# A change to a kernel

A Trainium2 kernel in Tile. Each change is traced through the code before it is run; then its result is given, and at the end why.

## The inputs

From the reference program:

~~~python
D_MODEL = 1024
BATCH = 1
SEQ = 2048
DEPTH = 1
CONV_CH = 512
CONV_WIDTH = 31
N_HEADS = 8
N_KV_HEADS = 2
HEAD_DIM = 64
WINDOW = 128
ATTN_BLOCK = 128
N_GROUPS = 4
EXPERTS_PER_GROUP = 8
N_EXPERTS = N_GROUPS * EXPERTS_PER_GROUP
EXPERT_TOP_K = 2
D_FF_EXPERT = 512
MOE_BLOCK = 128
NORM_EPS = 1e-6
Q_DIM = N_HEADS * HEAD_DIM
KV_DIM = N_KV_HEADS * HEAD_DIM
IN_COLS = 2 * CONV_CH + Q_DIM + 2 * KV_DIM + 2 * D_MODEL
kernel_name = "hybrid_conv_swa_sink_alibi_hiermoe"
_drawn_inputs = setup_inputs
def setup_inputs(seed: int = 0) -> dict:
    key = jax.random.key(seed)
    ks = jax.random.split(key, 24)
    f32 = jnp.float32
    def nrm(k, shape, scale):
        return jax.random.normal(k, shape, f32) * scale
    L = DEPTH
    return {
        "x": jax.random.normal(ks[0], (BATCH, SEQ, D_MODEL), f32),
        "g_mix": 1.0 + nrm(ks[1], (L, D_MODEL), 0.02),
        "w_in": nrm(ks[2], (L, D_MODEL, IN_COLS), D_MODEL ** -0.5),
        "w_dw": nrm(ks[3], (L, CONV_WIDTH, 1, CONV_CH), CONV_WIDTH ** -0.5),
        "b_dw": nrm(ks[4], (L, CONV_CH), 0.02),
        "ln_conv_g": 1.0 + nrm(ks[5], (L, CONV_CH), 0.02),
        "ln_conv_b": nrm(ks[6], (L, CONV_CH), 0.02),
        "sinks": nrm(ks[7], (L, N_HEADS), 0.5),
        "w_conv_out": nrm(ks[8], (L, CONV_CH, D_MODEL), CONV_CH ** -0.5),
        "w_attn_out": nrm(ks[9], (L, Q_DIM, D_MODEL), Q_DIM ** -0.5),
        "w_out": nrm(ks[10], (L, D_MODEL, D_MODEL), D_MODEL ** -0.5),
        "g_ffn": 1.0 + nrm(ks[11], (L, D_MODEL), 0.02),
        "w_group": nrm(ks[12], (L, D_MODEL, N_GROUPS), D_MODEL ** -0.5),
        "b_group": nrm(ks[13], (L, N_GROUPS), 0.01),
        "w_expert": nrm(ks[14], (L, D_MODEL, N_EXPERTS), D_MODEL ** -0.5),
        "b_expert": nrm(ks[15], (L, N_EXPERTS), 0.01),
        "w_gate": nrm(ks[16], (L, N_EXPERTS, D_MODEL, D_FF_EXPERT), D_MODEL ** -0.5),
        "w_up": nrm(ks[17], (L, N_EXPERTS, D_MODEL, D_FF_EXPERT), D_MODEL ** -0.5),
        "w_down": nrm(ks[18], (L, N_EXPERTS, D_FF_EXPERT, D_MODEL), D_FF_EXPERT ** -0.5),
        "g_final": 1.0 + nrm(ks[19], (D_MODEL,), 0.02),
    }
def setup_inputs(seed=0):
    import zlib
    import numpy as np
    out = dict(_drawn_inputs(seed))
    spreads = {}
    factors = {'g_mix': 3.146,
     'ln_conv_g': 10.199,
     'ln_conv_b': 11.262,
     'sinks': 37.742,
     'b_group': 24.378,
     'b_expert': 18.337,
     'g_final': 8.059,
     'b_dw': 6.489,
     'g_ffn': 4.526}
    for name, (base, spread) in spreads.items():
        noise = np.random.default_rng([zlib.crc32(name.encode()), seed]).standard_normal(out[name].shape)
        drawn = base * np.exp(spread * noise) if base else spread * noise
        out[name] = __import__('jax').numpy.asarray(drawn.astype(out[name].dtype))
    for name, factor in factors.items():
        out[name] = (out[name] * factor).astype(out[name].dtype)
    return out
~~~

## The kernel

This version passes the check below. Parts that the changes do not touch are left out, as marked.

~~~python
from contextlib import ExitStack
import concourse.bass as bass
import concourse.tile as tile
from concourse import mybir
from concourse._compat import with_exitstack
from concourse.masks import make_identity
F32 = mybir.dt.float32
F32R = mybir.dt.float32r
BF16 = mybir.dt.bfloat16
I32 = mybir.dt.int32
AF = mybir.ActivationFunctionType
OP = mybir.AluOpType
AX = mybir.AxisListType
ENG = mybir.EngineType
PSUM = bass.MemoryType.PSUM
T, D = 2048, 1024
CC, CW = 512, 31
NH, HD, WIN = 8, 64, 128
NG, EG, NE = 4, 8, 32
FF = 512
EPS = 1e-6
TC = 512
NCH = T // TC
# ... lines 24 to 29 left out
NT = TC // 128
ASIDE = 4
RAW = 9
WBUF = 16
AHEAD = 4
FIXED = 2
SPREAD = 7
FIRST = 6
# ... lines 38 to 43 stand in the diff
assert NE - 1 in LIGHTS
SLOTS = NE * NBMAX + EARLY
KD = D // 128
BIG = 1.0e30
def _f(ap):
    return ap.bitcast(F32)
def slope(h):
    return 2.0 ** (-8.0 * (h + 1) / NH)
def rsqrt(nc, pool, x, shape, scale, tag):
    V = nc.vector
    v = pool.tile(shape, F32, name=tag + "v")
    V.tensor_scalar(v, x, scale, EPS, op0=OP.mult, op1=OP.add)
    r = pool.tile(shape, F32, name=tag + "r")
# ... lines 57 to 63 left out
class Pace:
    SETS = {AF.Exp: 1, AF.Tanh: 1, AF.Silu: 3, AF.Sqrt: 4, AF.Ln: 5}
    def __init__(self, nc):
        self.nc, self.now, self.done, self.free, self.set, self.fill = nc, dict.fromkeys("PVS", 0.0), {}, {}, 0, None
        self.late = dict.fromkeys("PVS", 0.0)
        self.tensor, self.vector, self.scalar = [Paced(self, e, k) for e, k in
                                                 ((nc.tensor, "P"), (nc.vector, "V"), (nc.scalar, "S"))]
    def __getattr__(self, name):
        return getattr(self.nc, name)
    def cost(self, k, name, out, ins, args):
        n = out.free_size()
        if k == "P":
            slow = 4 if ins[0].dtype == F32 and name == "matmul" else 2 if name == "transpose" else 1
            return 0.422e-3 * n * slow
        if k == "V":
# ... lines 79 to 82 left out
            two = name in ("scalar_tensor_tensor", "tensor_tensor_reduce")
            return (0.13 if two else 0.07) + n * (6.3e-3 if name == "reciprocal" else 1.04e-3)
        c = max(0.09, 0.01 + 0.916e-3 * n)
        f = self.SETS.get(args[2]) if name == "activation" else None
# ... lines 87 to 89 left out
    def ready(self, k, *aps, slack=None):
        now = self.now["P"]
        return (max(self.done.get(a.tensor.name, 0.0) for a in aps) + 0.12 <= max(self.now[k], now) + self.late[k]
                and (slack is None or self.now[k] <= now + slack))
    def issue(self, k, name, call, args, kw):
        aps = [v for v in list(args) + list(kw.values()) if hasattr(v, "tensor") and hasattr(v, "free_size")]
        out = [aps[0]] + [kw[n] for n in ("accum_out",) if n in kw]
        if name == "tensor_tensor_reduce":
            out.append(aps[-1])
        dep = max([self.done.get(a.tensor.name, 0.0) for a in aps[1:] or aps]
                  + [self.free.get(aps[0].tensor.name, 0.0)]) + (0.0 if k == "P" else 0.12)
# ... lines 101 to 107 stand in the diff
            self.done[o.tensor.name] = end
        return call(*args, **kw)
class Paced:
    def __init__(self, pace, eng, key):
        self.pace, self.eng, self.key = pace, eng, key
    def __getattr__(self, name):
        call = getattr(self.eng, name)
        if name.endswith("dma_start"):
            return call
        return lambda *a, **kw: self.pace.issue(self.key, name, call, a, kw)
class Dense:
    def __init__(self, tc, ctx, psctx, con, a, d):
        self.tc, self.nc, self.con, self.a, self.d = tc, Pace(tc.nc), con, a, d
        ec = ctx.enter_context
        self.kv = ec(tc.tile_pool(name="dkv", bufs=1))
        self.q = ec(tc.tile_pool(name="dq", bufs=1))
        self.xn = ec(tc.tile_pool(name="xn", bufs=1))
        self.w = ec(tc.tile_pool(name="dw", bufs=1))
        self.sm = ec(tc.tile_pool(name="dsm", bufs=2))
        self.wp = ec(tc.tile_pool(name="dwp", bufs=2))
        self.wx = ec(tc.tile_pool(name="dwx", bufs=2))
        self.wk = ec(tc.tile_pool(name="dwk", bufs=1))
        con.dpool = ec(tc.tile_pool(name="dcon", bufs=1))
        self.gm = ec(tc.tile_pool(name="gm", bufs=24))
        self.ps = psctx.enter_context(tc.tile_pool(name="dps", bufs=1, space=PSUM))
# ... lines 133 to 140 stand in the diff
        return self.gm.tile([128, CW - 1 + TC], dt, name="gm")
    def scratch(self):
        return self.wk.tile([128, TC], F32, name="sg", bufs=3)
    def mm(self):
        return self.ps.tile([128, 512], F32, name="mm", bufs=4)
    def tp(self):
        return self.ps.tile([128, 512], F32, name="tp", bufs=2)
    def sc(self):
        return self.ps.tile([128, 2, 256], F32, name="sc", bufs=2)
    def split(self, hi, lo, src):
        self.nc.scalar.copy(hi, src)
        self.nc.vector.tensor_sub(lo, src, _f(hi))
    def plan(self):
        win = self.a.w_in.rearrange("(k p) c -> p k c", p=128)
        def cols(w, c0, n, s0=0):
# ... lines 156 to 159 left out
        conv = [[[cols(win, c0 + t * 128, 128)] for c0 in (CC, 0)] for t in range(4)]
        q0 = 2 * CC
        mid = [[cols(win, q0 + 512, 128)]]
        for j in range(4):
            mid.append([cols(win, q0 + (j + 4 * s) * HD, HD, s0=s * HD) for s in range(2)])
        mid.append([cols(win, q0 + 640, 128)])
        for j in range(KD):
            for s in range(2):
                mid.append([cols(win, q0 + 768 + s * D + j * 128, 128)])
        wao = self.a.w_attn_out.rearrange("(s j p) c -> s p j c", s=2, p=HD)
        wco = self.a.w_conv_out.rearrange("(k p) c -> p k c", p=128)
        for j in range(0, KD, 2):
            cs = slice(j * 128, (j + 2) * 128)
            mid.append([wide(wao[s], cs, 64 * s, 64 * s + 64) for s in range(2)])
        for j in range(0, KD, 2):
            mid.append([wide(wco, slice(j * 128, (j + 2) * 128))])
        wo = self.a.w_out.rearrange("(k p) c -> p k c", p=128)
        out = [[[wide(wo[:, 4 * s:4 * s + 4, :], slice(q * 256, (q + 1) * 256))] for s in range(2)] for q in range(4)]
# ... lines 178 to 184 left out
        def one(w):
            return w[bass.ds(self.e0, 1)].rearrange("o r c -> (o r) c")
        for k in range(0, KD, 2):
            for w in (self.a.w_gate, self.a.w_up):
                yield [(lambda r: r.rearrange("p (k c) -> p k c", c=FF),
# ... lines 190 to 219 left out
        for hi, lo, t in ws:
# ... lines 221 to 230 left out
        for _ in range(n):
            self.fetch()
            self.halve()
    def prod3(self, out, ws, xs, side=True):
        n = len(ws)
        for k in range(n):
            (wh, wl), (xh, xl) = ws[k], xs[k]
            for i, (w, x) in enumerate(((wh, xh), (wh, xl), (wl, xh))):
                self.nc.tensor.matmul(out, w, x, start=k == 0 and i == 0, stop=k == n - 1 and i == 2)
            if side:
                self.advance()
# ... lines 242 to 246 left out
        self.nc.done[x.tensor.name] = self.nc.now["P"] + 4.0
        return x
    def norm_in(self, c):
        nc, con = self.nc, self.con
# ... lines 251 to 284 left out
        (hi, lo), = self.weights()
# ... lines 286 to 289 left out
    def start(self):
        nc, con = self.nc, self.con
# ... lines 292 to 322 left out
        w, ps = self.take(2), [self.mm() for _ in range(2)]
# ... lines 324 to 339 left out
        for _ in self.turned(i, x):
            pass
    def conv_in(self, t, ps=None):
        nc = self.nc
        pg = ps[0] if ps else self.proj()
        sg = self.scratch()
        nc.scalar.activation(sg, pg, AF.Tanh, scale=0.5)
        pa = ps[1] if ps else self.proj()
        v = self.unit()
        nc.gpsimd.tensor_copy(v[:, 0:CW - 1], self.hist[:, t, :])
        nc.vector.scalar_tensor_tensor(v[:, CW - 1:], sg, 1.0, pa, op0=OP.add, op1=OP.mult)
        nc.gpsimd.tensor_copy(self.hist[:, t, :], v[:, TC:])
        if t == 0:
            self.acc = {}
        self.convs.append(self.conv(t, v))
# ... lines 355 to 390 left out
    def idle(self):
        return self.advance("V") or self.behind()
    def drain(self, t, until=None):
        while t[1] is not None and not (until and until()):
            self.go_on(t)
        if t in self.tasks and t[1] is None:
            self.tasks.remove(t)
# ... lines 398 to 405 stand in the diff
            p = self.proj()
            nc.scalar.activation(self.qhi[:, j, :], p, AF.Copy, scale=con.qs[:, j:j + 1])
            nc.vector.scalar_tensor_tensor(self.qlo[:, j, :], p, con.qs[:, j:j + 1], _f(self.qhi[:, j, :]),
                                           op0=OP.mult, op1=OP.subtract)
        p = self.proj()
        self.vc = self.scratch()
        nc.scalar.copy(self.vc, p)
    def conv(self, t, v):
        nc, con = self.nc, self.con
        a = self.acc[t] = self.unit()[:, :TC]
        for j in range(CW):
            if j == 0:
                nc.vector.tensor_scalar(a, v[:, 0:TC], con.cw[:, t, 0:1], con.cw[:, t, CW:CW + 1], op0=OP.mult,
                                        op1=OP.add)
            else:
                nc.vector.scalar_tensor_tensor(a, v[:, j:j + TC], con.cw[:, t, j:j + 1], a, op0=OP.mult, op1=OP.add)
            yield True
    def over_channels(self, tiles):
        nc, con = self.nc, self.con
        yield ("P", *tiles)
        p = self.mm()
        for t, x in enumerate(tiles):
            nc.tensor.matmul(p[t * 32:(t + 1) * 32, :], con.ones, x, start=True, stop=True, tile_position=(0, t * 32))
        yield ("S", p)
        part = self.scratch()
        nc.scalar.copy(part, p)
        yield ("P", part)
        nc.tensor.matmul(p, con.mean, part, start=True, stop=True)
        return p
    def conv_norm(self):
        nc, con = self.nc, self.con
# ... lines 437 to 440 left out
        for t in range(4):
# ... lines 442 to 444 left out
            sq.append(self.unit()[:, :TC])
            nc.scalar.activation(sq[t], acc[t], AF.Square)
        pv = yield from self.over_channels(sq)
        yield ("S", pv)
        rs, t2 = self.scratch(), self.scratch()
        nc.scalar.activation(rs, pv, AF.Ln, bias=con.eps)
        nc.scalar.activation(rs, rs, AF.Exp, scale=-0.5)
        nc.scalar.activation(t2, rs, AF.Square)
        nc.vector.scalar_tensor_tensor(t2, pv, EPS, t2, op0=OP.add, op1=OP.mult)
# ... lines 454 to 461 left out
        for t in range(4):
            y = self.scratch()
            nc.scalar.activation(y, acc[t], AF.Silu, bias=con.cw[:, t, CW + 2:CW + 3],
                                 scale=con.cw[:, t, CW + 1:CW + 2])
            yield ("S", y)
            hi, lo = [self.unit(F32R)[:, :TC] for _ in range(2)]
            nc.scalar.copy(hi, y)
            yield ("V", hi)
            nc.vector.tensor_sub(lo, y, _f(hi))
            self.y.append((hi, lo))
    def gate(self):
        p = self.proj()
        t = self.unit()[:, :TC]
        self.gates.append(t)
# ... lines 476 to 510 stand in the diff
        for j in range(4):
            nc.scalar.activation(S[:, j, k0:], S[:, j, k0:], AF.Exp, bias=nm[:, j:j + 1], accum_out=den[:, j:j + 1])
        s.den, s.es = den, es
    def roots(self, s):
        nc = self.nc
        nc.vector.tensor_tensor(s.den, s.den, s.es, OP.add)
        s.rd = self.sm.tile([128, 4], F32, name="rd")
        nc.vector.reciprocal(s.rd, s.den)
    def scaled(self, s):
        for j in range(4):
            self.nc.scalar.activation(s.S[:, j, s.k0:], s.S[:, j, s.k0:], AF.Copy, scale=s.rd[:, j:j + 1])
    def probs_t(self, s):
        s.kbs = range(1 if s.k0 else 0, 2)
        s.P = []
        for kb in s.kbs:
            yield ("P", s.S)
            p = self.tp()
# ... lines 528 to 543 stand in the diff
        for i in range(NT):
# ... lines 545 to 551 stand in the diff
        for i in range(9):
            if i < 8:
                yield ("V", *at[i].sc)
                yield from self.softmax(at[i])
            if i < 7:
                yield ("P", *at[i].sc)
                self.scores(at[i + 1])
# ... lines 559 to 565 stand in the diff
                self.roots(at[i])
            if i:
                yield ("S", s.o)
                self.heads(s)
            if i < 8:
                yield ("S", at[i].rd)
                self.scaled(at[i])
    def mix(self, c):
# ... lines 574 to 593 left out
    def merge_attn(self, c):
        nc = self.nc
        for j in range(0, KD, 2):
            (hi, lo), = self.weights()
            for s in range(2):
                p = self.mm()
                self.prod3(p, self.wtiles(hi, lo, s), [(self.qhi[:, k, :], self.qlo[:, k, :]) for k in range(4)])
# ... lines 601 to 608 left out
    def merge_conv(self, c):
        nc = self.nc
        self.mg = []
        for j in range(0, KD, 2):
            w, = self.weights()
            for s in range(2):
                p = self.mm()
                self.prod3(p, self.wtiles(*w, s), self.y)
# ... lines 617 to 619 left out
                hi, lo = [self.unit(F32R)[:, :TC] for _ in range(2)]
# ... lines 621 to 624 left out
    def out_proj(self, c, q):
# ... lines 626 to 638 left out
        ps = [p[:, 0:256] for p in (self.mm(), self.mm())] + [self.sc()[:, 0, :] for _ in range(2)]
# ... lines 640 to 657 left out
        nc, con, sm = self.nc, self.con, self.sm
# ... lines 659 to 674 left out
            hi, lo = [self.wp.tile([128, 512], F32R, name=n) for n in ("phi", "plo")]
# ... lines 676 to 725 left out
    def route(self, c, L):
        nc, con, sm = self.nc, self.con, self.sm
# ... lines 728 to 768 left out
        m2, i2, _ = yield from argmax(e2, EG, "b")
# ... lines 770 to 824 left out
        V.tensor_scalar(rw, eid, float(NBMAX), None, op0=OP.mult)
        V.scalar_tensor_tensor(rw, sp, float(SLOTS), rw, op0=OP.mult, op1=OP.add)
# ... lines 827 to 841 left out
        nc, con, sm = self.nc, self.con, self.sm
        V = nc.vector
        kr, mx = sm.tile([128, NE], F32, name="kr", bufs=1), sm.tile([128, 2], F32, name="mx", bufs=1)
        V.scalar_tensor_tensor(kr, con.run, float(NE), con.io32k, op0=OP.mult, op1=OP.add)
# ... lines 846 to 848 left out
        V.tensor_scalar(con.early, kr, float(EARLY), None, op0=OP.mult)
# ... lines 850 to 853 left out
        V.scalar_tensor_tensor(con.run, con.early, 128.0, con.run, op0=OP.mult, op1=OP.max)
        self.e0 = nc.values_load(e0, engines=[ENG.SP], min_val=0, max_val=NE - 1)
    def places(self):
        nc, con, pt = self.nc, self.con, self.tp()
# ... lines 858 to 864 left out
        V.scalar_tensor_tensor(kr, left, big, con.io32k, op0=OP.mult, op1=OP.add)
# ... lines 866 to 899 left out
    def early_in(self):
# ... lines 901 to 910 left out
            nc.done[x[b].tensor.name] = nc.now["P"] + 20.0
# ... lines 912 to 914 left out
        half = KD * EARLY * 128
        self.xe = [t[:, 0:half].rearrange("p (k t) -> p k t", k=KD) for t in x_]
        self.room = [[t[:, c:c + 1024] for t in ts] for ts, cs in ((x_, (half, half + 1024)), (q_, (0, 1024))) for c in cs]
        for b in range(EARLY):
            yield from self.turned(b, x[b], self.xe)
        self.raws += [(self.wx.tile([128, D], F32, name="x"), nc.now["P"]) for _ in range(2)]
    def early(self):
        nc, con = self.nc, self.con
        xs = [slice(b * 128, (b + 1) * 128) for b in range(EARLY)]
        acc = [[self.mm(), self.mm()], [self.sc().rearrange("p a b -> p (a b)") for _ in range(2)]]
        self.y, h, hT = [[self.mm(), self.mm()], acc[0]], [], []
        self.rtask[2] = None
        self.nc.late = dict(P=0.0, V=0.15, S=0.15)
        self.aside = ASIDE
        xhi, xlo = self.xe
        def gate_up(b, k, w, os=(0, 1)):
            for o in os:
                hi, lo = [t.rearrange("p (k c) -> p k c", c=FF) for t in w[o]]
                for i in range(2):
                    for n, (x, t) in enumerate(((xhi, hi), (xhi, lo), (xlo, hi))):
# ... lines 935 to 937 left out
        def hidden(b):
            h.append(self.scratch())
            nc.scalar.activation(h[b], acc[b][0], AF.Silu)
            nc.vector.scalar_tensor_tensor(h[b], h[b], _f(con.esl[:, b, 1:2]), acc[b][1], op0=OP.mult, op1=OP.mult)
        def hidden_t(b):
# ... lines 943 to 945 left out
            hT.append([self.wp.tile([128, 512], F32R, name=n) for n in ("phi", "plo")])
            self.split(*hT[b], p)
        def down(b, f, w):
            for n, (x, t) in enumerate(((0, 0), (0, 1), (1, 0))):
                for s in range(2):
                    nc.tensor.matmul(self.y[b][s], hT[b][x][:, f * 128:(f + 1) * 128], w[t][:, s * 512:(s + 1) * 512],
                                     start=f + n == 0, stop=f + n == 5)
# ... lines 953 to 964 left out
        for f in range(4):
            down(0, f, w[f])
            self.advance()
        hidden_t(1)
        for f in range(4):
            down(1, f, w[f])
            self.advance()
        self.drain(self.rtask)
# ... lines 973 to 979 stand in the diff
            bounds_check=T - 1, oob_is_err=False)
    def early_out(self):
        for b in range(EARLY):
            y = self.con.rows.tile([128, D], F32, name="h")
            self.nc.scalar.copy(y[:, 0:512], self.y[b][0])
            self.nc.vector.tensor_copy(y[:, 512:], self.y[b][1])
            self.nc.gpsimd.indirect_dma_start(
                out=self.d.h, out_offset=bass.IndirectOffsetOnAxis(ap=self.con.esl[:, b, 0:1], axis=0), in_=y,
                in_offset=None, compute_op=OP.add)
    def run(self):
# ... lines 990 to 993 left out
        self.slots = [(*[self.w.tile([128, 1024], F32R, name=f"w{n}{i}") for n in ("hi", "lo")], 0.0) for i in range(3)]
# ... lines 995 to 1008 left out
        self.early()
class Moe:
    def __init__(self, tc, ctx, con, a, d, out):
        self.tc, self.nc, self.con, self.a, self.d, self.out = tc, tc.nc, con, a, d, out[0]
        self.order = dict((i, i) for i in range(FIXED))
        ec = ctx.enter_context
        self.w = ec(tc.tile_pool(name="w", bufs=WBUF, reuse_waits="tile"))
        self.wk = ec(tc.tile_pool(name="mwk", bufs=1, reuse_waits="tile"))
        self.raw = ec(tc.tile_pool(name="raw", bufs=RAW, reuse_waits="tile"))
        self.W, self.sl, self.code, self.rawt = {}, {}, {}, []
    def setup(self, ctx):
        con = self.con
        self.ps = ctx.enter_context(self.tc.tile_pool(name="mps", bufs=1, space=PSUM))
        for n, bufs in (("pxe", 1), ("py0", 1), ("py1", 1), ("pxb", 3), ("pg", 1), ("pu", 1)):
            self.ps.tile([128, 512], F32, name=n, bufs=bufs)
# ... lines 1024 to 1032 stand in the diff
    def of(self, ap, i):
        e = self.order[i]
        return ap[e] if isinstance(e, int) else ap[bass.ds(e, 1)].rearrange("o r c -> (o r) c")
    def read(self, i, c, r):
        if c < KD:
            src = self.of((self.a.w_gate, self.a.w_up)[c % 2], i).rearrange("(k p) c -> p k c", p=128)
            self.nc.sync.dma_start(r.rearrange("p (k c) -> p k c", c=FF), src[:, c // 2 * 2:c // 2 * 2 + 2, :])
        else:
            src = self.of(self.a.w_down, i)
            self.nc.sync.dma_start(r, src[(c - KD) * 128:(c - KD + 1) * 128, :])
    def fetch(self, i, cs):
        out = []
        for c in cs if i < NE else ():
# ... lines 1046 to 1049 left out
            self.W.setdefault(i, {})[c] = (w[:, 0, :], w[:, 1, :])
            out.append((w, r))
        return out
    def fetch_ahead(self, n):
        self.ahead = {(0, c): self.fetch(0, [c])[0] for c in range(n)}
    def halve(self, ws):
        for w, r in ws:
            self.split(w[:, 0, :], w[:, 1, :], r)
    def load(self, i, cs):
        for c in cs:
            self.halve([self.ahead.pop((i, c))] if (i, c) in self.ahead else self.fetch(i, [c]))
# ... lines 1061 to 1078 stand in the diff
    def col(self, i, b):
        return self.sl[i][:, b, 0:1], _f(self.sl[i][:, b, 1:2])
    def gather(self, idx, xg, src=None):
        self.nc.gpsimd.indirect_dma_start(
            out=xg, out_offset=None, in_=self.d.xn2 if src is None else src, in_offset=bass.IndirectOffsetOnAxis(ap=idx, axis=0),
            bounds_check=T - 1, oob_is_err=False)
    def px(self, base):
        return self.ps.tile([128, 512], F32, name="pxb" if base else "pxe", bufs=3 if base else 1)
    def py(self, s):
        return self.ps.tile([128, 512], F32, name=f"py{s}", bufs=1)
    def pend_h(self, base):
        nc = self.nc
        ph = self.px(base)
        for f in range(4):
            nc.tensor.transpose(ph[:, f * 128:(f + 1) * 128], self.h[:, f * 128:(f + 1) * 128], self.con.ident)
        hi = self.wk.tile([128, 512], F32R, name="hThi")
        lo = self.wk.tile([128, 512], F32R, name="hTlo")
        self.split(hi, lo, ph)
        return hi, lo
    def down(self, W, hT, mid=None):
        nc = self.nc
        py = [self.py(s) for s in range(2)]
        for f in range(4):
            fs = slice(f * 128, (f + 1) * 128)
            whi, wlo = W[KD + f]
            for i, (h, w) in enumerate(((hT[0], whi), (hT[0], wlo), (hT[1], whi))):
                for s in range(2):
                    nc.tensor.matmul(py[s], h[:, fs], w[:, s * 512:(s + 1) * 512], start=f == 0 and i == 0,
                                     stop=f == 3 and i == 2)
            if mid and f == 1:
                mid()
        return py
    def result(self, py, copies=None):
        for s, copy in enumerate(copies or [self.nc.scalar.copy] * 2):
            copy(self.y[:, s * 512:(s + 1) * 512], py[s])
    def add(self, idx):
        self.nc.gpsimd.indirect_dma_start(
            out=self.d.h, out_offset=bass.IndirectOffsetOnAxis(ap=idx, axis=0), in_=self.y, in_offset=None,
            compute_op=OP.add)
    def scatter(self, py, copies=None):
        self.result(py, copies)
        self.add(self.idx)
    def rows_t(self, xg, base, mine, halves=False):
        x = self.wk.tile([128, 2, D], F32R, name="xt") if mine else self.xt
        for k0, k1, s in ((0, 2, 0), (2, 4, 1), (4, KD, 2)):
            pt = self.px(base) if base or s == 2 else self.py(s)
            for k in range(k0, k1):
                self.nc.tensor.transpose(pt[:, (k - k0) * 128:(k - k0 + 1) * 128], xg[:, k * 128:(k + 1) * 128],
                                         self.con.ident)
            pt = pt[:, 0:(k1 - k0) * 128]
            if halves:
                x_ = self.halves()[:, k0:k1]
                self.split(x_[:, :, :, 0, :], x_[:, :, :, 1, :], pt.rearrange("p (k h t) -> p k h t", h=2, t=64))
                continue
            ss = slice(k0 * 128, k1 * 128)
            self.split(x[:, 0, ss], x[:, 1, ss], pt)
        return x
    def halves(self):
        return self.xt.rearrange("p a d -> p (a d)").rearrange("p (k h s t) -> p k h s t", h=2, s=2, t=64)
    def block(self, e, col, x, pend, rest=(), mid=None, after=None, late=None, base=False):
        nc, con = self.nc, self.con
# ... lines 1140 to 1142 left out
        def gate_up(k0, k1, apart=False):
            W = self.W[e]
            if apart:
                for c in range(2):
                    for i, (x, part) in enumerate(((xhi, 0), (xhi, 1), (xlo, 0))):
                        for k in range(k0, k1):
                            w = W[k // 2 * 2 + c][part]
                            nc.tensor.matmul((pg, pu)[c], x[:, k * 128:(k + 1) * 128],
                                             w[:, k % 2 * FF:(k % 2 + 1) * FF], start=False, stop=i == 2 and k == KD - 1)
                return
            for i, (x, part) in enumerate(((xhi, 0), (xhi, 1), (xlo, 0))):
                st, sp = i == 0, i == 2
                ks = [(k, p) for k in range(k0, k1) for p in (0, 1)]
                if st and k0 == 0:
                    ks.sort(key=lambda kp: kp[1])
                for k, c in ks:
                    w = W[k // 2 * 2 + c][part]
                    nc.tensor.matmul((pg, pu)[c], x[:, k * 128:(k + 1) * 128], w[:, k % 2 * FF:(k % 2 + 1) * FF],
                                     start=st and k == 0, stop=sp and k == KD - 1)
        if e == NE - 1 and base:
            hT = self.pend_h(base)
            self.load(e, rest[:KD - AHEAD])
            ws = self.fetch(e, rest[KD - AHEAD:])
            self.scatter(self.down(pend, hT))
            self.halve(ws)
            self.rows_in(col)
            gate_up(0, KD)
        else:
            gate_up(0, 2)
            self.load(e, rest[:2])
            hT = self.pend_h(base) if pend is not None else None
# ... lines 1174 to 1178 left out
            py = self.down(pend, hT) if pend is not None else None
            if after:
                after()
            if pend is not None:
                self.scatter(py)
            if late:
                late()
            gate_up(4, KD, True)
        self.hidden((pg, pu), col)
        self.keep(col)
    def hidden(self, p, col):
        self.nc.scalar.activation(self.sg, p[0], AF.Silu)
        self.nc.vector.scalar_tensor_tensor(self.h, self.sg, col[1], p[1], op0=OP.mult, op1=OP.mult)
    def keep(self, col, half=None):
        self.idx = col[0]
        if self.light:
            return
        if half is None:
            self.nc.gpsimd.tensor_copy(self.pidx, col[0])
            return
        for h in range(2):
            rows = slice(64 * h, 64 * h + 64)
            self.nc.gpsimd.tensor_copy(self.pidx[rows, :], (col[0] if h == half else self.con.dump)[rows, :])
        self.idx = self.pidx
    def run(self):
        tc, nc = self.tc, self.nc
        self.sl[0] = self.con.sl
# ... lines 1206 to 1220 stand in the diff
            def late():
                self.rows_t(self.xe, True, False, True)
            self.block(e, self.col(e, 0), self.rows_t(self.xb, True, True), self.W.get(e - 1), range(AHEAD, 12),
                       early, after, None if light else late, True)
            self.W.pop(e - 1, None)
            if not light:
                self.extra(e)
                self.idx = self.pidx
        self.last(self.col(NE - 1, 0)[0])
        with tc.If(self.has(LIGHTS[0], 1)):
            self.add(self.col(NE - 1, 0)[0])
            for i in LIGHTS:
# ... lines 1233 to 1236 left out
    def more_rows(self, i):
        self.x[i] = self.raw.tile([128, D], F32, name="r")
        self.read_rows(i)
    def norm_setup(self):
        self.gf, self.sq = self.xe, self.xt[:, 0, :]
        self.nc.sync.dma_start(self.gf, self.a.g_final.unsqueeze(0).to_broadcast([128, D]))
    def rows_in(self, col):
        self.x, self.ss = {}, self.wk.tile([128, T // 128 + 1], F32, name="ss")
# ... lines 1245 to 1247 left out
        self.gather(col[0], self.xb, self.d.h[0:T, :])
# ... lines 1249 to 1252 left out
    def root(self, i0, i1):
        return rsqrt(self.nc, self.wk, self.ss[:, i0:i1], [128, i1 - i0], 1.0 / D, f"f{i0}")
# ... lines 1255 to 1262 left out
    def last(self, idx):
        nc, n = self.nc, T // 128
        self.squares(1)
        hT = self.pend_h(True)
        self.norm(0, 2)
        py = self.down(self.W[NE - 1], hT)
        self.squares(2)
        self.norm(2)
        self.result(py)
# ... lines 1272 to 1274 left out
        nc.vector.tensor_add(self.xb, self.xb, self.y)
        nc.scalar.activation(self.sq, self.xb, AF.Square, accum_out=self.ss[:, n:n + 1])
        self.squares(3)
        self.norm(3)
        self.scale(self.xb, self.root(n, n + 1))
# ... lines 1280 to 1282 left out
        nc.gpsimd.indirect_dma_start(
            out=self.out, out_offset=bass.IndirectOffsetOnAxis(ap=idx, axis=0), in_=self.xb, in_offset=None,
# ... lines 1285 to 1293 left out
    def left(self, i):
        last = NE - 1
        self.load_code(i)
        with self.tc.If(self.has(i, 1)):
            self.read_slots(i, self.sl[last])
            self.gather(self.col(last, 1)[0], self.xe)
            for c in range(12):
                r = self.rawt[c % RAW]
                self.read(i, c, r)
                self.split(*self.W[last][c], r)
            self.block(last, self.col(last, 1), self.rows_t(self.xe, False, False), None)
            self.scatter(self.down(self.W[last], self.pend_h(False)))
# ... lines 1306 to 1350 stand in the diff
def constants(tc, ctx, a):
    nc = tc.nc
    con = NS()
    con.pool = ctx.enter_context(tc.tile_pool(name="con", bufs=1))
    con.rows = ctx.enter_context(tc.tile_pool(name="rows", bufs=NT))
    con.ident = con.pool.tile([128, 128], F32, name="ident")
    make_identity(nc, con.ident)
    con.eps = con.pool.tile([128, 1], F32, name="eps")
    nc.vector.memset(con.eps, EPS)
    return con
def conv_constants(tc, con, a, dn):
    nc, p = dn.nc, con.dpool
    con.cw = p.tile([128, 4, CW + 5], F32, name="cw")
# ... lines 1364 to 1366 left out
    nc.sync.dma_start(rows[CW + 1:CW + 2, :], a.ln_conv_g)
    nc.sync.dma_start(rows[CW + 2:CW + 3, :], a.ln_conv_b)
    nc.sync.dma_start(rows[CW + 3:CW + 5, :], a.g_ffn.rearrange("o (r c) -> (o r) c", r=2))
    for t in range(4):
        pc = dn.tp()[:, 0:CW + 5]
        nc.tensor.transpose(pc, rows[:, t * 128:(t + 1) * 128], con.ident[0:CW + 5, 0:CW + 5])
        nc.vector.tensor_copy(con.cw[:, t, :], pc)
# ... lines 1374 to 1394 stand in the diff
        nc.gpsimd.memset(con.mean[t * 32:t * 32 + 1, :], 1.0 / CC)
    con.ones = p.tile([128, 32], F32, name="ones")
    nc.gpsimd.memset(con.ones, 1.0)
    con.one = p.tile([128, 128], BF16, name="one")
    nc.gpsimd.memset(con.one, 1.0)
    con.tri = p.tile([128, 128], BF16, name="tri")
    nc.gpsimd.affine_select(con.tri, con.one, [[1, 128]], OP.is_gt, 0.0, base=0, channel_multiplier=-1)
    con.iom = p.tile([128, EG], F32, name="iom")
    nc.gpsimd.iota(con.iom, pattern=[[1, EG]], base=-32, channel_multiplier=0, allow_small_or_imprecise_dtypes=True)
    con.sel = p.tile([72, 36], F32, name="sel")
    nc.vector.tensor_add(con.sel, con.ident[0:72, 0:36], con.ident[0:72, 36:72])
    con.gffn = p.tile([128, D], F32, name="gffn")
    nc.sync.dma_start(con.gffn, a.g_ffn.to_broadcast([128, D]))
    con.sinks = p.tile([128, NH], F32, name="sinks")
    nc.sync.dma_start(con.sinks, a.sinks.to_broadcast([128, NH]))
    con.br = p.tile([128, 36], F32, name="br")
    nc.sync.dma_start(con.br[:, 0:NG], a.b_group.to_broadcast([128, NG]))
    nc.sync.dma_start(con.br[:, NG:], a.b_expert.to_broadcast([128, NE]))
    con.rel = p.tile([128, 2 * WIN], BF16, name="rel")
# ... lines 1414 to 1417 left out
    con.qs = p.tile([128, NH // 2], F32, name="qs")
    for h in range(NH):
        nc.gpsimd.memset(con.qs[h // 4 * 64:h // 4 * 64 + 64, h % 4:h % 4 + 1], HD ** -0.5 / slope(h))
    con.wr = p.tile([128, KD, 72], F32R, name="wr")
# ... lines 1422 to 1428 left out
    nc.vector.tensor_sub(con.wr[:, :, 36:72], wr, _f(con.wr[:, :, 0:36]))
    e, z = [dn.wx.tile([128, D], F32, name="x") for _ in range(2)]
    e = e.bitcast(I32).rearrange("p (c w) -> p c w", w=2)
    nc.gpsimd.memset(e, 0)
    nc.gpsimd.iota(e[:, :, 0], pattern=[[0, NE * NBMAX]], base=T, channel_multiplier=1)
    sv = dn.d.slots.rearrange("(p c) w -> p c w", p=128)
    nc.sync.dma_start(sv[:, 0:NE * NBMAX, :], e)
    nc.sync.dma_start(sv[:, NE * NBMAX:, :], e[:, 0:EARLY, :])
# ... lines 1437 to 1439 left out
def block_kernel(ctx, tc, x, g_mix, w_in, w_dw, b_dw, ln_conv_g, ln_conv_b, sinks, w_conv_out, w_attn_out, w_out,
# ... lines 1441 to 1444 left out
    a.b_dw, a.ln_conv_g, a.ln_conv_b, a.sinks = b_dw, ln_conv_g, ln_conv_b, sinks
# ... lines 1446 to 1451 left out
    d.slots = nc.dram_tensor("slot_scratch", [128 * SLOTS, 2], I32, kind="Internal").ap()
    d.scat = []
    con = constants(tc, ctx, a)
# ... lines 1455 to 1457 left out
    con.gmix = con.dpool.tile([128, D], F32, name="gmix")
# ... lines 1459 to 1475 left out
def kernel(**inputs):
# ... lines 1477 to 1483 left out
    for name in _INS:
        arr = _np.ascontiguousarray(inputs[name])
        arrays[f"in_{name}_dram"] = arr
        args.append(nc.dram_tensor(f"in_{name}_dram", arr.shape, _mybir.dt.from_np(arr.dtype), kind="ExternalInput").ap())
    for i, (shape, dtype) in enumerate(_OUTS):
        dt = _mybir.dt.from_np(_np.dtype(dtype))
        args.append(nc.dram_tensor(f"out_{i}_dram", shape, dt, kind="ExternalOutput").ap())
# ... lines 1491 to 1494 left out
~~~

## The check

Each version is built for the chip and then run in the instruction-level simulator with its race detector on. The run must end, and the outputs must be finite and agree with the reference within bounds. A version can fail by a data race, a semaphore race, a deadlock, NaN or inf, wrong values, a read of memory that it has not written, or a refusal by the build. The simulator fills memory that was never written with NaN and refuses most reads of bytes that still belong to an earlier tile. Tile gives a tile its slot at its first write; tiles of one tag take their slots in the order in which the code first writes them, while other ready work may be reordered; a deadlock over slots is found when the kernel is built. The race detector takes semaphore waits and drains, with what follows from them, as order. Queue order serves between TensorE's matmuls and transposes, except in the row-tile case below; on another engine it does not order a compute instruction's write after an earlier compute instruction's read, whatever the distance. It also counts as data races, when nothing orders them, two engines on one PSUM bank and 32-partition quadrant, reads included; two matmuls from different row tiles of one tiling mode into one bank and quadrant; and two Pool instructions in which different Q7 cores both read or both write the same 16 partitions, the cores being counted from each operand's start partition. A wait on an engine's compute instruction covers its earlier compute instructions. Most reads of SBUF or PSUM bytes last written under another tensor's name are refused, padding included.

## Change 1, to the kernel above

~~~diff
--- before.py
+++ after.py
@@ -38,6 +38,7 @@
 NORMS = 0, 2, 4, 7, 9, 12, 16
 EARLY = 2
 NBMAX = T // 128
+NSL = 3
 LIGHT = 15
 LIGHTS = [FIXED + (r * SPREAD + FIRST) % (NE - FIXED) for r in range(NE - FIXED - LIGHT, NE - FIXED)]
 assert (NE - FIXED - LIGHT + 1) * (2 * 128 + 1) > 2 * T
@@ -101,7 +102,7 @@
         if k == "V" and self.fill:
             while self.now["V"] + STEP < dep and self.fill():
                 pass
-        beside = kw.get("tile_position", (0, 0))[1] > 0
+        beside = max(kw.get("tile_position", (0, 0))) > 0
         end = max(self.now[k], dep) + (0.03 if beside else self.cost(k, name, aps[0], aps[1:], args))
         self.now[k] = end
         for o in out:
@@ -133,8 +134,8 @@
         wk = self.wk
         self.hist = wk.tile([128, 4, CW - 1], F32, name="hist")
         self.nc.vector.memset(self.hist, 0.0)
-        self.khi, self.klo, self.vhi, self.vlo = [
-            self.kv.tile([128, 128 + TC], F32R, name=n) for n in ("khi", "klo", "vhi", "vlo")]
+        self.khi, self.klo = [self.kv.tile([128, 128 + TC], F32R, name=n) for n in ("khi", "klo")]
+        self.v = self.kv.tile([128, 128 + TC], F32, name="v")
         self.xhi, self.xlo = [self.xn.tile([128, KD, TC], F32R, name=n) for n in ("xhi", "xlo")]
         self.qhi, self.qlo = [self.q.tile([128, 4, TC], F32R, name=n) for n in ("qhi", "qlo")]
     def unit(self, dt=F32):
@@ -398,8 +399,9 @@
     def qkv(self, c):
         nc, con = self.nc, self.con
         if c:
-            for t in (self.khi, self.klo, self.vhi, self.vlo):
+            for t in (self.khi, self.klo):
                 nc.scalar.copy(t[:, 0:128], _f(t[:, TC:]))
+            nc.scalar.copy(self.v[:, 0:128], self.v[:, TC:])
         p = self.proj()
         self.split(self.khi[:, 128:], self.klo[:, 128:], p)
         for j in range(4):
@@ -476,35 +478,38 @@
         return t, p
     def at(self, c, i):
         s = NS()
-        s.n, s.kv = i // 2, i % 2
+        s.n, s.p = i // 2, i % 2
         s.k0 = 128 if c == 0 and s.n == 0 else 0
-        s.ps = slice(64 * s.kv, 64 * s.kv + 64)
+        s.js = slice(2 * s.p, 2 * s.p + 2)
         s.qs = slice(s.n * 128, s.n * 128 + 128)
+        s.heads = [kv * 4 + 2 * s.p + hh for kv in range(2) for hh in range(2)]
         return s
     def scores(self, s):
         s.S = self.con.rows.tile([128, 4, 256], F32, name="h")
         ks = slice(s.n * 128 + s.k0, s.n * 128 + 256)
-        s.sc = []
-        for pair in range(2):
-            p = self.sc()
-            s.sc.append(p)
-            for hh in range(2):
-                j = pair * 2 + hh
-                ops = ((self.qhi, self.khi), (self.qhi, self.klo), (self.qlo, self.khi))
-                for i, (q, k) in enumerate(ops):
-                    self.nc.tensor.matmul(p[:, hh, s.k0:], q[s.ps, j, s.qs], k[s.ps, ks], start=i == 0, stop=i == 2)
+        s.sc = [self.sc() for _ in range(2)]
+        for hh in range(2):
+            ops = ((self.qhi, self.khi), (self.qhi, self.klo), (self.qlo, self.khi))
+            for i, (q, k) in enumerate(ops):
+                for kv in range(2):
+                    ps = slice(64 * kv, 64 * kv + 64)
+                    self.nc.tensor.matmul(s.sc[kv][:, hh, s.k0:], q[ps, 2 * s.p + hh, s.qs], k[ps, ks], start=i == 0,
+                                          stop=i == 2, tile_position=(64 * kv, 0))
     def softmax(self, s):
         nc, con, sm = self.nc, self.con, self.sm
-        S, k0, kv = s.S, s.k0, s.kv
-        sink = con.sinks[:, kv * 4:kv * 4 + 4]
+        S, k0 = s.S, s.k0
+        def two(t):
+            return t.rearrange("p (k j) -> p k j", k=2)
+        sink = two(con.sinks)[:, :, s.js]
         m = sm.tile([128, 4], F32, name="m")
         for j in range(4):
             nc.vector.tensor_tensor_reduce(S[:, j, k0:], s.sc[j // 2][:, j % 2, k0:], con.rel[:, k0:],
-                                           slope(kv * 4 + j), sink[:, j:j + 1], OP.subtract, OP.max, m[:, j:j + 1])
+                                           slope(s.heads[j]), con.sinks[:, s.heads[j]:s.heads[j] + 1], OP.subtract,
+                                           OP.max, m[:, j:j + 1])
         nm = sm.tile([128, 4], F32, name="nm")
         nc.vector.tensor_scalar(nm, m, -1.0, None, op0=OP.mult)
         es = sm.tile([128, 4], F32, name="es")
-        nc.vector.tensor_tensor(es, sink, nm, OP.add)
+        nc.vector.tensor_tensor(two(es), sink, two(nm), OP.add)
         yield ("S", nm)
         den = sm.tile([128, 4], F32, name="den")
         nc.scalar.activation(es, es, AF.Exp)
@@ -528,16 +533,19 @@
             for j in range(4):
                 self.nc.tensor.transpose(p[:, j * 128:(j + 1) * 128], s.S[:, j, kb * 128:(kb + 1) * 128],
                                          self.con.ident)
-            hi, lo = [self.wp.tile([128, 512], F32R, name=n) for n in ("phi", "plo")]
-            self.split(hi, lo, p)
-            s.P.append((hi, lo))
+            s.P.append(self.wp.tile([128, 512], F32, name="pT", bufs=3))
+            self.nc.scalar.copy(s.P[-1], p)
     def values(self, s):
-        s.o = self.mm()
-        self.prod3(s.o, [tuple(v[:, (s.n + kb) * 128:(s.n + kb + 1) * 128] for v in (self.vhi, self.vlo))
-                         for kb in s.kbs], s.P, False)
+        s.o = self.mm()[:, 0:256]
+        n = len(s.kbs)
+        for b, kb in enumerate(s.kbs):
+            for kv in range(2):
+                c = (s.n + kb) * 128 + 64 * kv
+                self.nc.tensor.matmul(s.o[64 * kv:64 * kv + 64, :], self.v[:, c:c + 64],
+                                      s.P[b][:, kv * 256:(kv + 1) * 256], start=b == 0, stop=b == n - 1,
+                                      tile_position=(0, 64 * kv))
     def heads(self, s):
-        src = s.o[s.ps, :].rearrange("p (j q) -> p j q", q=128)
-        self.split(self.qhi[s.ps, :, s.qs], self.qlo[s.ps, :, s.qs], src)
+        self.split(self.qhi[:, s.js, s.qs], self.qlo[:, s.js, s.qs], s.o.rearrange("p (j q) -> p j q", q=128))
     def attention(self, c):
         yield ("P", self.vc)
         pv = self.tp()
@@ -545,7 +553,7 @@
             ts = slice(i * 128, (i + 1) * 128)
             self.nc.tensor.transpose(pv[:, ts], self.vc[:, ts], self.con.ident)
         yield ("S", pv)
-        self.split(self.vhi[:, 128:], self.vlo[:, 128:], pv)
+        self.nc.scalar.copy(self.v[:, 128:], pv)
         at = [self.at(c, i) for i in range(8)]
         yield ("P", self.qlo, self.klo)
         self.scores(at[0])
@@ -559,7 +567,7 @@
             if i:
                 s = at[i - 1]
                 yield from self.probs_t(s)
-                yield ("P", s.P[-1][1])
+                yield ("P", s.P[-1])
                 self.values(s)
             if i < 8:
                 yield ("V", at[i].den)
@@ -973,7 +981,7 @@
         self.nc.late = dict.fromkeys("PVS", 0.0)
     def first(self):
         nc, con = self.nc, self.con
-        nc.sync.dma_start(con.sl, self.d.slots.rearrange("(p c) w -> p c w", p=128)[:, 0:NBMAX, :])
+        nc.sync.dma_start(con.sl, self.d.slots.rearrange("(p c) w -> p c w", p=128)[:, 0:NSL, :])
         con.xb, con.xe = [con.rows.tile([128, D], F32, name="h") for _ in range(2)]
         nc.gpsimd.indirect_dma_start(
             out=con.xb, out_offset=None, in_=self.d.xn2, in_offset=bass.IndirectOffsetOnAxis(ap=con.sl[:, 0, 0:1], axis=0),
@@ -1024,9 +1032,9 @@
         t, self.y = [con.rows.tile([128, D], F32, name="h") for _ in range(2)]
         self.h, self.sg = t[:, 0:FF], t[:, FF:]
         self.pidxs = [self.wk.tile([128, 1], I32, name=f"pidx{i}") for i in range(2)]
-        self.xb, self.xe, self.row = con.xb, con.xe, con.row
+        self.xbs, self.xe, self.row = [con.xb, self.wk.tile([128, D], F32, name="xb")], con.xe, con.row
         self.xt = self.wk.tile([128, 2, D], F32R, name="xe")
-        self.f = self.wk.tile([128, 2, FF], F32, name="f")
+        self.f = self.wk.tile([128, FF], F32, name="f")
     def split(self, hi, lo, src):
         self.nc.scalar.copy(hi, src)
         self.nc.vector.tensor_sub(lo, src, _f(hi))
@@ -1061,18 +1069,18 @@
     def load_slots(self, i):
         if i >= NE:
             return
-        self.sl[i] = self.wk.tile([128, NBMAX, 2], I32, name="sl", bufs=4)
+        self.sl[i] = self.wk.tile([128, NSL, 2], I32, name="sl", bufs=5)
         if i not in self.order:
             self.load_code(i)
         self.read_slots(i, self.sl[i])
     def read_slots(self, i, t):
         sv = self.d.slots.rearrange("(p c) w -> p c w", p=128)
         if i < FIXED:
-            cols = slice(i * NBMAX, (i + 1) * NBMAX)
+            cols = slice(i * NBMAX, i * NBMAX + t.shape[1])
         else:
             self.order[i] = self.code[i] % NE
             cols = bass.ds(self.nc.values_load(self.row[0:1, NE + i:NE + i + 1], engines=[ENG.SP], min_val=0,
-                                               max_val=SLOTS - NBMAX), NBMAX)
+                                               max_val=SLOTS - NBMAX), t.shape[1])
         self.nc.sync.dma_start(t, sv[:, cols, :])
     def load_code(self, i):
         self.code[i] = self.nc.values_load(self.row[0:1, i:i + 1], min_val=0, max_val=2 * NE * NBMAX + NE - 1)
@@ -1206,15 +1214,22 @@
         self.load_slots(1)
         for i in range(FIXED):
             self.load_code(i)
+        self.gather(self.col(0, 1)[0], self.xe)
+        self.gather(self.col(1, 0)[0], self.xbs[1])
+        self.load_slots(2)
         for e in range(NE):
             light = self.light = e in LIGHTS
             self.pidx = self.pidxs[e % 2]
-            if not light:
+            self.xb = self.xbs[e % 2]
+            if e and not light and e - 1 not in LIGHTS:
                 self.gather(self.col(e, 1)[0], self.xe)
             nxt = []
             def early():
-                self.load_slots(e + 2)
-                self.gather(self.col(e + 1, 0)[0], self.xb)
+                self.load_slots(e + 3)
+                if light and e + 1 < NE and e + 1 not in LIGHTS:
+                    self.gather(self.col(e + 1, 1)[0], self.xe)
+                if e + 2 < NE:
+                    self.gather(self.col(e + 2, 0)[0], self.xb)
             def after():
                 nxt.extend(self.fetch(e + 1, range(AHEAD)))
                 self.halve(nxt)
@@ -1306,45 +1321,62 @@
     def has(self, i, b, big=False):
         return self.code[i] > (2 * b + 1 + big) * NE - 1
     def extra(self, e):
-        tc, nc = self.tc, self.nc
-        with tc.If(self.has(e, 1)):
+        with ExitStack() as arms:
             self.idx = self.col(e, 0)[0]
-            self.small(e, 0)
-            with tc.If(self.has(e, 1, True)):
-                self.small(e, 1)
-                with tc.If(self.has(e, 2)):
-                    self.idx = self.pidx
-                    with tc.For_i(2, (self.code[e] // NE + 1) // 2) as i:
-                        cc = self.wk.tile([128, 2], I32, name="cc")
-                        nc.gpsimd.tensor_copy(cc, self.sl[e][:, bass.ds(i, 1), :].rearrange("p a b -> p (a b)"))
-                        self.gather(cc[:, 0:1], self.xe)
-                        self.block(e, (cc[:, 0:1], _f(cc[:, 1:2])), self.rows_t(self.xe, False, False), self.W[e])
-                        self.idx = self.pidx
-    def small(self, e, half):
+            for q in range(4):
+                arms.enter_context(self.tc.If(self.has(e, 1 + q // 2, q % 2)))
+                self.small(e, q)
+            arms.enter_context(self.tc.If(self.has(e, 3)))
+            self.blocks(e)
+    def blocks(self, e):
+        sl = self.wk.tile([128, NBMAX, 2], I32, name="slots")
+        self.read_slots(e, sl)
+        with self.tc.For_i(3, (self.code[e] // NE + 1) // 2) as i:
+            cc = self.wk.tile([128, 2], I32, name="cc")
+            self.nc.gpsimd.tensor_copy(cc, sl[:, bass.ds(i, 1), :].rearrange("p a b -> p (a b)"))
+            self.gather(cc[:, 0:1], self.xe)
+            self.idx = self.pidx
+            self.block(e, (cc[:, 0:1], _f(cc[:, 1:2])), self.rows_t(self.xe, False, False), self.W[e])
+            self.idx = self.pidx
+    def small(self, e, q):
         nc, W = self.nc, self.W[e]
-        col = self.col(e, 1)
+        col, half = self.col(e, 1 + q // 2), q % 2
         own, other = [slice(64 * h, 64 * h + 64) for h in (half, 1 - half)]
         p = [self.ps.tile([128, FF], F32, name=n, bufs=1) for n in ("pg", "pu")]
         x = self.halves()[:, :, half].rearrange("p k s t -> p k (s t)")
+        copies = (nc.scalar.copy, nc.vector.tensor_copy)
         def products(c):
             for part in range(2):
                 for k in range(KD):
                     nc.tensor.matmul(p[c], x[:, k], W[k // 2 * 2 + c][part][:, k % 2 * FF:(k % 2 + 1) * FF],
                                      start=k + part == 0, stop=k == KD - 1 and part == 1)
         def whole(c):
-            f = self.f[own, c, :]
+            f = (self.sg, self.f)[c][own, :]
             nc.scalar.copy(f, p[c][other, :])
             nc.vector.tensor_add(f, f, p[c][own, :])
             return f
-        products(0)
-        hT = self.pend_h(False)
-        products(1)
-        g = whole(0)
-        nc.scalar.activation(g, g, AF.Silu)
-        py = self.down(W, hT)
+        if q == 1:
+            self.gather(self.col(e, 2)[0], self.xe)
+        if q == 2:
+            hT = self.pend_h(False)
+            self.rows_t(self.xe, False, False, True)
+            py = self.down(W, hT)
+            products(0)
+            self.scatter(py, copies)
+            products(1)
+            g = whole(0)
+            nc.scalar.activation(g, g, AF.Silu)
+        else:
+            products(0)
+            hT = self.pend_h(False)
+            products(1)
+            g = whole(0)
+            nc.scalar.activation(g, g, AF.Silu)
+            py = self.down(W, hT)
         u = whole(1)
         nc.vector.scalar_tensor_tensor(self.h[own, :], g, col[1][own, :], u, op0=OP.mult, op1=OP.mult)
-        self.scatter(py, (nc.scalar.copy, nc.vector.tensor_copy))
+        if q != 2:
+            self.scatter(py, copies)
         self.keep(col, half)
 class NS:
     pass
@@ -1374,21 +1406,21 @@
         nc.vector.tensor_scalar(con.cw[:, t, 0:CW], pc[:, 0:CW], 0.5, None, op0=OP.mult)
 def dense_constants(tc, con, a, dn):
     nc, d, p = dn.nc, con.pool, con.dpool
-    con.io32k = d.tile([128, NE], F32, name="io32k")
+    con.io32k = p.tile([128, NE], F32, name="io32k")
     nc.gpsimd.iota(con.io32k, pattern=[[1, NE]], base=0, channel_multiplier=0, allow_small_or_imprecise_dtypes=True)
-    con.late = d.tile([128, NE], F32, name="late")
+    con.late = p.tile([128, NE], F32, name="late")
     nc.gpsimd.memset(con.late, 1.0)
     nc.gpsimd.memset(con.late[:, 0:FIXED], -1.0)
-    con.pid = d.tile([128, 2], F32, name="pid")
+    con.pid = p.tile([128, 2], F32, name="pid")
     nc.gpsimd.iota(con.pid[:, 0:1], pattern=[[0, 1]], base=0, channel_multiplier=1, allow_small_or_imprecise_dtypes=True)
     nc.vector.tensor_scalar(con.pid[:, 1:2], con.pid[:, 0:1], float(FIXED), None, op0=OP.is_ge)
-    con.run, con.early = [d.tile([128, NE], F32, name=n) for n in ("run", "early")]
+    con.run, con.early = [p.tile([128, NE], F32, name=n) for n in ("run", "early")]
     nc.gpsimd.memset(con.run, 0.0)
     con.row = d.tile([1, 2 * NE], I32, name="row")
     con.dump = d.tile([128, 1], I32, name="dump")
     nc.gpsimd.iota(con.dump, pattern=[[0, 1]], base=T, channel_multiplier=1)
     con.esl = d.tile([128, EARLY, 2], I32, name="esl")
-    con.sl = d.tile([128, NBMAX, 2], I32, name="sl")
+    con.sl = d.tile([128, NSL, 2], I32, name="sl")
     con.mean = p.tile([128, 128], F32, name="mean")
     nc.gpsimd.memset(con.mean, 0.0)
     for t in range(4):
~~~

### Trace

1. Hunks in order.
- `NSL = 3`: columns per slot table.
- `beside`: Pace's time estimate only.
- `vhi`/`vlo` become one F32 tile `v` [128, 640]; `qkv` copies its history.
- `at`, `scores`, `softmax`: a trip is a head pair `s.p` for both kv groups; two row tiles write two `sc` banks.
- `probs_t`, `values`, `heads`, `attention`: tag `pT` (bufs=3), fp32 column-tiled matmuls into one `mm` bank.
- `first`, `con.sl`, `load_slots`, `read_slots`: tables [128, 3, 2], tag `sl` bufs=5.
- `setup`: new tile `xb`; `f` halves.
- `run`: gathers move earlier and alternate over `xbs`.
- `extra`, `blocks`, `small`: four half blocks, loop from 3, tag `slots`, `sg` as buffer.
- Five constants move from `con` to `dcon`.

2. `scores`. Can two row tiles meet in one bank? An `sc` tile is 2×256×4 = 2048 B, one bank. Row tile 0 writes only `s.sc[0]`, row tile 64 only `s.sc[1]`, both live at once. A reused slot waits for the VectorE reads, which waited for the earlier matmuls. Within a bank hh=0 runs i=0..2 before hh=1 sets `start`; the Trainium skill ("PSUM — Partial Sum Buffer") states that matmuls complete in program order and that the first-matmul flag clears bits, not data. The hh=0 sums survive. Operands start at partition `64 * kv`, matching `tile_position`.

3. Head mapping. i=0: heads [0,1,4,5]; i=3: n=1, p=1, heads [2,3,6,7]; i=7 the same heads with n=3. `s.sc[j // 2][:, j % 2]` is kv=j//2, hh=j%2, the order of `s.heads`. `two(con.sinks)[:, :, s.js]` at p=1 gives columns 2,3,6,7, agreeing with `two(nm)`. Query column j holds head j on partitions 0–63 and j+4 on 64–127, so `q[ps, 2*s.p+hh]` is head 4kv+2p+hh.

4. `values`. `v` has tokens on partitions and column block×128+64kv+d. For n=3, kb=1, kv=1, c=576 and the slice ends at 640, the tile's edge. At chunk 0, n=0, `kbs` is {1}, so the unwritten columns 0:128 are skipped. Two groups are open in one bank: kv=0 on quadrants 0–1, kv=1 on 2–3. The same PSUM page states that groups in different quadrants are independent, and K=128 makes both one row tile. `heads` reads columns 0:256 on all 128 partitions, all written, and overwrites `qhi[:, js, qs]`, which within `attention` only this trip's `scores` read. ScalarE reads `s.o` into `hi`, and the VectorE subtraction reads `hi`, which orders the two PSUM reads. `pT` holds at most two live tiles per trip against 3 slots.

5. Tag `sl`. During block e the pending scatter may use `sl[e-1]` (after a light expert), while `early` writes `sl[e+3]`: e-1..e+3 is five tables for five slots. `early` at e=0 reads `sl[2]`, loaded before the loop; at e=29 it reads `sl[31]`, loaded at e=28. Highest column read is 2, by `col(e, 2)`; `left` reads column 1. `blocks` loads its own 16 columns into `slots` before `cc` reads them, with offset bound SLOTS−16.

6. Gather schedule. LIGHTS = {3,5,7,10,12,14,17,19,21,23,24,26,28,30,31}. `xe` for e=0 is gathered before the loop, for e=1,2 at the top, for e=4 in `early` of light 3, which never reads `xe`. At e=23 the next is light, so nothing; e=24 serves 25. `xbs[e%2]` is transposed by `rows_t`, evaluated before `block` runs, and then refilled for e+2. e=31 uses `xbs[1]`, filled at e=29. The call of `mid` stands in left-out lines.

7. First write of `xb`. It is `gather(self.col(1, 0)[0], self.xbs[1])`. Empty slots hold T+p > `bounds_check=T - 1`, so those rows are skipped, yet `rows_t` transposes all 128. Is that read refused? No memset is printed. Whether a skipped row counts as written, the Trainium skill does not say. The printed evidence: `con.xe` and `con.xb` are fresh tiles whose printed first write is such a gather, `xe` with mostly empty second blocks, so the gather likely claims its whole destination. The contents differ, since `xb` lies over dense-phase bytes, not former `h` rows. A bad row stays in its own token partition through gate, up and down and is added to dump row T+p, outside `h[0:T]`. The output is protected by that index; a NaN on the way remains possible if expert 1 has under 128 tokens and those bytes were never written.

8. `extra`. Thresholds are code > 95, 127, 159, 191, then 223, so 3, 4, 5, 6, 7 halves. With 7 halves the loop runs 3..(7+1)//2 = 4, one trip on block 3. With 6 the arms cover blocks 1 and 2 fully. Nothing is skipped or repeated.

9. `small`. q=0 scatters the base block with column 0; `keep` sets `pidx` to the own half plus dump rows. q=1 scatters that half and refills `xe` with column 2; `xt` already holds block 1 from `late`. q=2: `pend_h` uses `pxe` and releases it after the split; `rows_t` takes `py0`, `py1`, `pxe`, each read before `down` first writes its `py` pair, so the single slots form no cycle. `products(0)` follows the rewrite of `xt`. `scatter` still sees q=1's `pidx`, since `keep` comes last. q=3 reads half 1 of the new `xt`. `whole` writes `sg[own]` and `f[own]` before reading them, and `g`, `u`, `col[1][own]` share a start partition. The other half of `f` is never read.

10. SBUF, expert phase, per partition. `w` 16×8192 = 131072 (shape inferred from `w[:, 0, :]`), `raw` 36864, `rows` 16384, `xt` and `xe` 16384, `hThi/lo` 4096, `f` 2048, `xb` 4096: 210944. `con`: 512+32+256+32+32+32 = 896. Small tags: `sl` 160, `slots` 128, `pidx` 64, `cc` 32, `ss` 96: 480. Total 212320 against about 212,800, the ≈208 KiB of the Trainium skill ("SBUF — State Buffer"). That leaves about 500 B for the `rsqrt` tags, whose count is left out; seven tags at two 32 B tiles need 448. Growth over the passing version is 2048−544−96−224 = 1184 B. The dense phase grows 6144−2560 = 3584 B; its total cannot be formed.

11. Moved constants. Every printed use of `io32k`, `run` and `early` outside `dense_constants` is in Dense methods; of the tiles made there `Moe` shows only `row`, `dump`, `sl`, which stay in `con`. Uses of `late` and `pid` are left out.

12. Weighing. No printed line gives a fault certain on every schedule. Possible ones, in order met: no space at build (step 10, the printed sum fits), then skipped rows of `xb` (step 7, data-dependent). The riskiest new access is the full read of `xbs[1]` after a partial gather; the slot fill `base=T` confines any bad row to a dump row. The row-tile hazard is closed by `s.sc[kv]`. The version should pass.

Verdict before the run: it passes the check (chance of passing: 60 in 100).

### Result

The version produced NaN or inf.

~~~text
NonfiniteError: pxb_12147 has 294 nan elements, 0.897216796875%
~~~

## Trying a fix

Step 7 found it. The count gives 294 / 0.00897216796875 = 32768 = 128 × 256, a two-transpose slice that `rows_t` reads from `pxb`. Rows the gather skipped in `xbs[1]` supply the NaN; only this buffer lacks former `h` contents. It needs finite contents before its first gather.

~~~diff
--- before.py
+++ after.py
@@ -1216,4 +1216,5 @@
             self.load_code(i)
         self.gather(self.col(0, 1)[0], self.xe)
+        nc.gpsimd.memset(self.xbs[1], 0.0)
         self.gather(self.col(1, 0)[0], self.xbs[1])
         self.load_slots(2)
~~~

The memset writes all 128 × 1024 elements and Tile orders the gather after it, so skipped rows hold zeros, and later skips leave zeros or earlier finite rows. It adds no tile and no SBUF bytes. The memset becomes the first write of `xb` and carries the slot's waits, directly before a gather that needed them anyway. The larger risk is a race or wrong value in the later experts or the new half blocks, which the NaN may have hidden. Chance of passing: 72 in 100.

The patched version passed the check.

The run confirms that zeros before the first gather remove the NaN, and that the full write ahead of it builds and brings no race. The patched version was not run on a chip. The patch cures the fault and gives up no part of the change; it adds only one Pool write before that gather. The run does not show which rows were skipped. It reports no fault in the later experts or the half blocks, feared in the forecast, but it does not show which of the `If` arms were taken.

## Why change 1 failed

The rule comes from the check: a NaN read from an intermediate tile can be a failure, whether or not it reaches an output. A partial gather supplies only the rows it names, so a reader of all 128 rows needs finite contents beneath it. Before the change, the same gathers went only into `con.xb` and `con.xe`, whose `h` slots likely held finite dense-phase data.

Harm on a chip is unclear. Bad rows are aimed at dump rows, but the Trainium skill ("TensorE: Matmul & The Clock Gate") describes a transpose as a matmul against the identity, so that a NaN stays in its own row there is not established. In the simulator it did not spread over the tokens: 294 is not a multiple of 128, the width of one transposed block. Nor is it a multiple of 256, so the skipped rows were NaN only in part.

The trace in hindsight. Step 7 reached the access and let it go: "The output is protected by that index; a NaN on the way remains possible if expert 1 has under 128 tokens and those bytes were never written." Step 12 ranked it "data-dependent" and closed it with `base=T`. Two things went unchecked. First, the dump index guards only the output, while the check can fail a NaN on the way, and the transpose into `pxb` comes long before those rows are scattered. Second, the condition was never sized: 2·T/NE = 4096/32 = 128 tokens is the mean load, so a first block short of 128 rows is an ordinary case. The claim that a bad row "stays in its own token partition" also skipped the transposes, for which no source was given.

Step 7's inference that the gather claims its whole destination is not contradicted: the read was not refused. Step 10's dense-phase growth leaves out the 96 B that the smaller `con.sl` gives back, so it is 3488 B, not 3584 B; nothing turned on it. The space concern of step 10 did not occur: the patched version has the same tiles and builds.

To carry over. When a change adds a tile whose first write is a bounds-checked gather that may skip rows, and the next reader takes all 128 rows, look for a full write before the gather and estimate from the input sizes how often rows are skipped. A dump index downstream does not close the read.
